# A change to a kernel

A Trainium2 kernel in Tile. Each change is traced through the code before it is run; then its result is given, and at the end why.

## The inputs

From the reference program:

~~~python
D_MODEL = 1024
BATCH = 1
SEQ = 128
DEPTH = 2
DEC_BATCH = 1
DEC_SEQ = 1024
PAST_LEN = 128
GRID_W = 64
N_MIXERS = 2
N_A = (DEPTH + 1) // 2
N_B = DEPTH // 2
HG_HEADS = 8
HG_DK = D_MODEL // HG_HEADS
HG_DV = D_MODEL // HG_HEADS
SCAN_CHUNK = 64
MIX_CHUNK = 128
ROWS_PER_CHUNK = MIX_CHUNK // GRID_W
CM_GROUPS = 8
CM_GROUP_W = D_MODEL // CM_GROUPS
D_FF = 4 * D_MODEL
N_MOD = 6
EPS = 1e-6
kernel_name = "hybrid_hgrn2_chunkmlp_diffusion_step"
_first_inputs = setup_inputs
_narrow_inputs = setup_inputs
~~~

The reference program's inputs, by name, type and shape:

~~~text
x_prompt: float32 [1, 128, 1024]
x_sample: float32 [1, 1024, 1024]
state_hgrn: float32 [1, 1, 2, 8, 128, 128]
c: float32 [1, 1024]
c_ctx: float32 [1024]
ada_w: float32 [2, 1024, 6144]
ada_b: float32 [2, 6144]
norm_mix_g: float32 [2, 1024]
norm_mlp_g: float32 [2, 1024]
mlp_w1: float32 [2, 1024, 4096]
mlp_w2: float32 [2, 4096, 1024]
hgrn_w_in: float32 [1, 1024, 5120]
hgrn_lb_logits: float32 [2, 2, 1024]
hgrn_onorm_g: float32 [1, 8, 128]
hgrn_w_out: float32 [1, 1024, 1024]
cm_w_in: float32 [1, 1024, 2048]
cm_ln_g: float32 [1, 1024]
cm_ln_b: float32 [1, 1024]
cm_w_s: float32 [1, 8, 128, 128]
cm_b_s: float32 [1, 8, 128]
cm_w_out: float32 [1, 1024, 1024]
final_norm_g: float32 [1024]
~~~

## The kernel

This version passes the check below. Parts that the changes do not touch are left out, as marked.

~~~python
from contextlib import ExitStack
import concourse.bass as bass
import concourse.tile as tile
from concourse import mybir
from concourse._compat import with_exitstack
F32 = mybir.dt.float32
F32R = mybir.dt.float32r
U8 = mybir.dt.uint8
AF = mybir.ActivationFunctionType
ALU = mybir.AluOpType
PSUM = bass.MemoryType.PSUM
EPS = 1e-6
T = 1152
NC = 9
TB = 384
NTB = 3
KD = 8
V_NORM_MIX = 0
V_NORM_MLP = 16
V_FINAL = 32
V_LN_G = 40
V_LN_B = 48
V_ONORM = 56
V_LOGIT = 64
V_COND = 96
V_ADA_B = 112
V_COLS = 208
def cut(t, off, dims):
    a = t[:]
    return bass.AP(a.tensor, a.offset + off, [list(a.ap[0])] + [list(d) for d in dims])
# ... lines 31 to 55 left out
):
    nc = tc.nc
    const = ctx.enter_context(tc.tile_pool(name="const", bufs=1))
    big = ctx.enter_context(tc.tile_pool(name="big", bufs=1))
    wpool = ctx.enter_context(tc.tile_pool(name="wpool", bufs=2))
    scr = ctx.enter_context(tc.tile_pool(name="scr", bufs=4))
    psum = ctx.enter_context(tc.tile_pool(name="psum", bufs=4, space=PSUM))
    vec_sb = const.tile([128, V_COLS], F32, name="vec_sb")
    nc.sync.dma_start(out=vec_sb, in_=vecs)
    id_sb = const.tile([128, 128], F32, name="id_sb")
    sel_sb = const.tile([128, 6], F32, name="sel_sb")
    pick = const.tile([128, 4], F32R, name="pick")
    mask_sb = const.tile([128, 5, 32], U8, name="mask_sb")
    ones_d = const.tile([128, 128], F32, name="ones_d")
    ones_h = const.tile([128, 128], F32, name="ones_h")
    eps_sb = const.tile([128, 1], F32, name="eps_sb")
    sc32 = const.tile([128, KD, 32], F32, name="sc32")
    sgc = const.tile([128, KD, 2], F32, name="sgc")
    mod = const.tile([128, 2, 48, 2], F32, name="mod")
    amod = const.tile([128, 4, KD, 2], F32, name="amod")
    lb = const.tile([128, 16], F32, name="lb")
    oml = const.tile([128, 16], F32, name="oml")
    lbm = const.tile([128, 16], F32, name="lbm")
# ... lines 79 to 86 left out
    def alloc_x():
        for k in range(KD):
            t = big.tile([128, T], F32, tag="X", name=f"x{k}", bufs=KD)
            xtiles[k] = t
    def ptile(name):
        return big.tile([128, TB], F32R, tag="P", name=name, bufs=48)
    def stile(name, n=TB):
        return scr.tile([128, n], F32, tag="s", name=name)
    def zps(name):
        return psum.tile([128, TB], F32, tag="z", name=name)
    def gps(name):
        return psum.tile([128, TB], F32, tag="g", name=name, bufs=3)
    def ranges(j):
        return [(0, 128, 0), (128, TB, 1)] if j == 0 else [(0, TB, 1)]
    def tbs(j):
        return slice(j * TB, (j + 1) * TB)
    specs = []
# ... lines 104 to 106 left out
    for part in range(2):
        for p in range(4):
            specs.append((w_out[part, p], [2, 4, 128], nc.vector if part == 0 else nc.gpsimd))
    def mlp_specs(l):
        for b in range(8):
            for n in range(4):
                specs.append((w1[l, 4 * b + n], [KD, 128], nc.gpsimd if b == 0 else nc.vector))
            for p in range(4):
                specs.append((w2[l, b, p], [2, 4, 128], nc.gpsimd if b == 7 else nc.vector))
# ... lines 116 to 124 left out
    wextra = []
    wrot = [0]
    raws = {}
    whl = {}
    wstate = {"load": 0, "split": 0, "use": 0}
    def w_load():
        i = wstate["load"]
        if i >= len(specs):
            return
        src, shape, _ = specs[i]
        raw = wpool.tile([128] + shape, F32, tag="raw", name="wraw", bufs=2)
        nc.sync.dma_start(out=raw, in_=src)
        raws[i] = raw
        wstate["load"] += 1
    def w_split():
        i = wstate["split"]
        if i >= len(specs):
            return
        if wstate["load"] <= i:
            w_load()
        _, shape, eng = specs[i]
        if wextra:
            wrot[0] = (wrot[0] + 1) % 4
            pool, sfx = (wextra[0], "x") if wrot[0] < 2 else (wpool, "")
        else:
            pool, sfx = wpool, ""
        raw = raws.pop(i)
        hi = pool.tile([128] + shape, F32R, tag="wh" + sfx, name="whi")
        lo = pool.tile([128] + shape, F32R, tag="wl" + sfx, name="wlo")
        nc.scalar.activation(hi, raw, AF.Copy)
        eng.tensor_tensor(out=lo, in0=raw, in1=hi.bitcast(F32), op=ALU.subtract)
        whl[i] = (hi, lo)
        wstate["split"] += 1
        while wstate["load"] < min(len(specs), wstate["split"] + (2 if wextra else 1)):
            w_load()
    def w_next():
        i = wstate["use"]
        wstate["use"] += 1
        while wstate["split"] <= i:
            w_split()
        return whl.pop(i)
    def w_ahead(depth=None):
        d = depth if depth is not None else (3 if wextra else 1)
        n = 0
        while wstate["split"] < wstate["use"] + d and n < 2:
            w_split()
            n += 1
    def mm3(ps, wh, wl, act, n, k0=0, k1=None):
        for k in range(k0, n if k1 is None else k1):
            ah, al = act(k)
            nc.tensor.matmul(ps, wh(k), ah, start=(k == 0), stop=False)
            nc.tensor.matmul(ps, wh(k), al, start=False, stop=False)
            nc.tensor.matmul(ps, wl(k), ah, start=False, stop=(k == n - 1))
    def mm_k(ps, w, act):
        mm3(ps, lambda k: w[0][:, k, :], lambda k: w[1][:, k, :], act, KD)
    def mm_p(ps, w, n2, act):
        mm3(ps, lambda k: w[0][:, n2, k, :], lambda k: w[1][:, n2, k, :], act, 4)
    def split(dst_h, dst_l, src, eng):
        nc.scalar.activation(dst_h, src, AF.Copy)
        eng.tensor_tensor(out=dst_l, in0=src, in1=dst_h.bitcast(F32), op=ALU.subtract)
    ada_pool = [wpool, "raw", 2]
    def ada_load(l, s, k0, per):
        pool, tag, bufs = ada_pool
        raw = pool.tile([128, per, 512], F32, tag=tag, name="adar", bufs=bufs)
        kp, k2 = divmod(k0, 2)
        nc.sync.dma_start(out=raw, in_=ada_w[s, kp, :, k2:k2 + per, :])
        return raw
    def ada_gen(slabs, depth=1, tag="n", per=2):
        todo = [(l, s, k0) for l, s in slabs for k0 in range(0, KD, per)]
        bufs = 1 if tag == "n" else 3
        ahead = [ada_load(*t, per) for t in todo[:depth]]
        ps = None
        for i, (l, s, k0) in enumerate(todo):
            yield
            if k0 == 0:
                ps = psum.tile([128, 512], F32, tag=tag, name="adaps", bufs=bufs)
            raw = ahead.pop(0)
            for k2 in range(per):
                kk = k0 + k2
                g = kk % 4
                nc.tensor.matmul(ps[32 * g:32 * g + 32, :], sc32[:, kk, :], raw[:, k2, :],
                                 start=(kk < 4), stop=(kk >= 4))
            if i + depth < len(todo):
                ahead.append(ada_load(*todo[i + depth], per))
            if k0 + per == KD:
                sbs = []
                for hf in range(2):
                    sb = stile("adas", 256)
                    nc.scalar.activation(sb, ps[:, hf * 256:(hf + 1) * 256], AF.Copy)
                    sbs.append(sb)
                yield
                pt = psum.tile([128, 4, 2], F32, tag=tag, name="adapt", bufs=bufs)
                for q in range(4):
                    nc.tensor.matmul(pt[:, q, :], sbs[q // 2][:, (q % 2) * 128:(q % 2 + 1) * 128], sel_sb[:, 0:2],
                                     start=True, stop=True)
                c0 = V_ADA_B + 48 * l + 4 * s
                nc.vector.tensor_tensor(out=mod[:, l, 4 * s:4 * s + 4, :], in0=pt,
                                        in1=vec_sb[:, c0:c0 + 4].unsqueeze(2).to_broadcast([128, 4, 2]), op=ALU.add)
    def ada_vec(l, s0, per, load, bc_tile, part):
        n = 48 - s0
        todo = [(qt, g) for qt in range(4) for g in range(n // per)]
        ahead = [load(*t) for t in todo[:2 // per or 1]]
        bc = None
        for i, (qt, g) in enumerate(todo):
            if g == 0:
                bc = bc_tile()
                for hf in range(2):
                    row = stile("row", 256)
                    nc.sync.dma_start(out=row, in_=crow[qt, hf].to_broadcast([128, 256]))
                    b = bc[:, hf * 256:(hf + 1) * 256]
                    yield
                    nc.scalar.activation(b, row, AF.Sigmoid)
                    nc.vector.tensor_tensor(out=b, in0=b, in1=row, op=ALU.mult)
            raw = ahead.pop(0)
            for p in range(per):
                if p % 2 == 0:
                    yield
                s = s0 + per * g + p
                for c in range(2):
                    acc = mod[:, l, s, c:c + 1] if qt == 0 else part[:, s - s0, c:c + 1]
                    junk = psum.tile([128, 256], F32, tag="g", name="junk", bufs=3)
                    nc.vector.scalar_tensor_tensor(out=junk, in0=raw[:, p], scalar=1.0,
                                                   in1=bc[:, c * 256:(c + 1) * 256],
                                                   op0=ALU.mult, op1=ALU.mult, accum_out=acc)
            j = i + (2 // per or 1)
            if j < len(todo):
                ahead.append(load(*todo[j]))
            if g == n // per - 1:
                c0 = V_ADA_B + 48 * l + s0
                add = part if qt else vec_sb[:, c0:c0 + n].unsqueeze(2).to_broadcast([128, n, 2])
                nc.vector.tensor_tensor(out=mod[:, l, s0:], in0=mod[:, l, s0:], in1=add, op=ALU.add)
    def ada_vec0():
        def load(qt, g):
            raw = wpool.tile([128, 4, 256], F32, tag="raw", name="adav", bufs=2)
            nc.sync.dma_start(out=raw, in_=ada_w0[qt, g])
            return raw
        def bc_tile():
            return psum.tile([128, 512], F32, tag="n", name="bc", bufs=1)
        return ada_vec(0, 16, 4, load, bc_tile, mod[:, 1, 16:, :])
    def ada_vec1(pool):
        part = pool.tile([128, 48, 2], F32, name="part")
        def load(qt, s):
            raw = pool.tile([128, 1, 256], F32, tag="ada", name="adav", bufs=2)
            nc.sync.dma_start(out=raw, in_=ada_w1[qt, s])
            return raw
        def bc_tile():
            return pool.tile([128, 512], F32, tag="bc", name="bc", bufs=1)
        return ada_vec(1, 0, 1, load, bc_tile, part)
    def make_a(i, k0=0, k1=KD):
        l, sub = divmod(i, 2)
        sc = mod[:, l, 24 * sub + 8 + k0:24 * sub + 8 + k1, :]
        g0 = (V_NORM_MIX if sub == 0 else V_NORM_MLP) + 8 * l
        g = vec_sb[:, g0 + k0:g0 + k1].unsqueeze(2).to_broadcast([128, k1 - k0, 2])
        nc.vector.scalar_tensor_tensor(out=amod[:, i, k0:k1], in0=sc, scalar=1.0, in1=g, op0=ALU.add, op1=ALU.mult)
    accs = {}
    sq_pool = [scr, "s", 4]
    def sq_step(j, k, eng=None):
        xs = xtiles[k][:, tbs(j)]
        if j not in accs:
            acc = scr.tile([128, TB], F32, tag="acc", name="acc", bufs=1)
            nc.scalar.activation(acc, xs, AF.Square)
            accs[j] = acc
        else:
            p, tag, n = sq_pool
            sq = p.tile([128, TB], F32, tag=tag, name="sq", bufs=n)
            nc.scalar.activation(sq, xs, AF.Square)
            (eng or (nc.vector if k == 7 else nc.gpsimd)).tensor_tensor(out=accs[j], in0=accs[j], in1=sq, op=ALU.add)
    rstds = {}
    def rms_fin(j, pool=None):
        ss = psum.tile([128, TB], F32, tag="n", name="ss", bufs=1)
        nc.tensor.matmul(ss, ones_d, accs.pop(j), start=True, stop=True)
        r = (pool or scr).tile([128, TB], F32, tag="rstd", name="rstd", bufs=1)
        nc.scalar.activation(r, ss, AF.Sqrt, bias=eps_sb[:, 0:1])
        nc.vector.reciprocal(r, r)
        rstds[j] = r
    H = {}
    def norm_a(i, j, k):
# ... lines 302 to 305 left out
        t = stile("nt")
        hh = ptile("hh")
        for a, b, c in ranges(j):
            sl = slice(j * TB + a, j * TB + b)
            av = amod[:, i, k, c:c + 1]
            bv = mod[:, l, 24 * sub + k, c:c + 1]
            nc.vector.scalar_tensor_tensor(out=t[:, a:b], in0=xtiles[k][:, sl], scalar=av, in1=r[:, a:b],
                                           op0=ALU.mult, op1=ALU.mult)
            nc.scalar.activation(hh[:, a:b], t[:, a:b], AF.Identity, bias=bv)
        return t, hh
    def norm_b(i, j, k, t, hh):
        l, sub = divmod(i, 2)
        hl = ptile("hl")
        for a, b, c in ranges(j):
            bv = mod[:, l, 24 * sub + k, c:c + 1]
            nc.vector.scalar_tensor_tensor(out=hl[:, a:b], in0=t[:, a:b], scalar=bv,
                                           in1=hh[:, a:b].bitcast(F32), op0=ALU.add, op1=ALU.subtract)
        H[k, j] = (hh, hl)
    def norm_gen(i, j, fin=True, k0=0, k1=KD):
        if fin:
# ... lines 326 to 328 left out
        for k in range(k0, k1):
            cur = norm_a(i, j, k)
            if last:
                norm_b(i, j, k - 1, *last)
                yield
            last = cur
        norm_b(i, j, k1 - 1, *last)
        yield
    def drain(g):
        for _ in g:
            pass
    def step(g):
        next(g, None)
    def hact(j):
        return lambda k: H[k, j]
    def resid(l, m, n, j, ps):
        for a, b, c in ranges(j):
            xs = xtiles[n][:, j * TB + a:j * TB + b]
            g = mod[:, l, 8 * m + n, c:c + 1]
            nc.vector.scalar_tensor_tensor(out=xs, in0=ps[:, a:b], scalar=g, in1=xs, op0=ALU.mult, op1=ALU.add)
    def qstep(queue):
        while queue:
            try:
                next(queue[0])
                return True
            except StopIteration:
                queue.pop(0)
        return False
    def qdrain(queue):
        while qstep(queue):
            pass
    def idle():
        return iter(())
    def first_groups(body, pend):
        ws = [w_next()]
        for j in range(NTB):
            for i in range(3):
                if j == 0 and i > 0:
                    ws.append(w_next())
                if i == 0 and j < 2:
                    while len(pend) > 2 - j:
                        qstep(pend)
                body(i, ws[i], j)
                if j == 2 and i > 0:
                    w_split()
                for _ in range(3):
                    qstep(pend)
                if j == 1 and i == 2:
                    qdrain(pend)
    def tail_groups(bodies, make_norm, per_step, lag, per_w):
        queue = []
        for j in range(NTB):
            for n, body in enumerate(bodies):
                if j and n == lag:
                    queue.append(make_norm(j - 1))
                body(j)
                for _ in range(per_step):
                    qstep(queue)
                if j == 0 and n == 0:
                    w_ahead()
                if j == NTB - 1 and n >= per_w and n % per_w == 0:
                    w_split()
        queue.append(make_norm(NTB - 1))
        return queue
    with tc.manual_schedule():
        l0 = vec_sb[:, V_LOGIT:V_LOGIT + 16]
        l1 = vec_sb[:, V_LOGIT + 16:V_LOGIT + 32]
        nc.vector.tensor_tensor(out=lbm, in0=l0, in1=l1, op=ALU.max)
        nc.vector.tensor_tensor(out=lb, in0=l0, in1=lbm, op=ALU.subtract)
        nc.vector.tensor_tensor(out=oml, in0=l1, in1=lbm, op=ALU.subtract)
        nc.scalar.activation(lb, lb, AF.Exp)
        nc.scalar.activation(oml, oml, AF.Exp)
        nc.vector.tensor_tensor(out=oml, in0=oml, in1=lb, op=ALU.add)
        nc.vector.reciprocal(lbm, oml)
        nc.vector.tensor_tensor(out=lb, in0=lb, in1=lbm, op=ALU.mult)
        nc.vector.tensor_scalar(out=oml, in0=lb, scalar1=-1.0, scalar2=1.0, op0=ALU.mult, op1=ALU.add)
        alloc_x()
        nc.sync.dma_start(out=sel_sb, in_=sel)
        nc.vector.tensor_copy(pick, sel_sb[:, 2:6])
        for k in range(KD):
            nc.sync.dma_start(out=xtiles[k][:, tbs(0)], in_=xT[k, :, tbs(0)])
        zp0 = {}
        with tc.tile_pool(name="start", bufs=14, reuse_waits="tile") as sp:
            ada_pool[:] = [sp, "ada", 14]
            def steps(g, n):
                for _ in range(n):
                    step(g)
            def loads(j):
                for k in range(KD):
                    nc.sync.dma_start(out=xtiles[k][:, tbs(j)], in_=xT[k, :, tbs(j)])
            def squares(j, eng):
                for k in range(KD):
                    sq_step(j, k, eng)
            ada = ada_gen([(0, 2), (0, 0)], depth=8, tag="g")
            step(ada)
            w_load()
            loads(1)
            ada2 = ada_gen([(0, 3), (0, 1)], depth=8, tag="g")
            step(ada2)
            w_load()
            nc.sync.dma_start(out=id_sb, in_=ident)
            loads(2)
            squares(0, nc.vector)
            rms_fin(0, sp)
            steps(ada, 10)
            make_a(0, 0, 4)
            w_split()
            w0 = w_next()
            drain(norm_gen(0, 0, False, 0, 4))
            squares(1, nc.vector)
            def z0_half(j, k0, k1):
                if j not in zp0:
                    zp0[j] = zps("zps")
                mm3(zp0[j], lambda k: w0[0][:, k, :], lambda k: w0[1][:, k, :], hact(j), KD, k0, k1)
            z0_half(0, 0, 4)
            steps(ada2, 5)
# ... lines 445 to 449 left out
            drain(ada2)
            ada_pool[:] = [wpool, "raw", 2]
            drain(norm_gen(0, 0, False, 4, 8))
            z0_half(0, 4, 8)
        for k, _ in enumerate(norm_gen(0, 1, False, 4, 8)):
            sq_step(2, 2 * k, nc.gpsimd)
            sq_step(2, 2 * k + 1, nc.gpsimd)
        def start_norms():
            for _ in range(10):
                yield
            for _ in norm_gen(0, 2):
                yield
            mk = stile("mk", 160)
            nc.sync.dma_start(out=mk, in_=masks)
            nc.vector.tensor_copy(mask_sb.rearrange("p l t -> p (l t)"), mk)
            yield
        pend0 = start_norms()
        OG = {}
        ogt = {}
        with tc.tile_pool(name="gla", bufs=1, reuse_waits="tile") as gla:
            def z_groups(h):
                st = {}
                def silu(dst):
                    def f(j, ps):
                        s = stile("sig")
                        nc.scalar.activation(s, ps, AF.Sigmoid)
                        nc.vector.tensor_tensor(out=dst[:, tbs(j)], in0=ps, in1=s, op=ALU.mult)
                    return f
                def vtok(vt):
                    def f(j, ps):
                        s = stile("vT")
                        nc.scalar.activation(s, ps, AF.Copy)
                        return lambda: vtr(vt, j, s)
                    return f
                def vtr(vt, j, s):
                    tp = gps("vtp")
                    for c in range(3):
                        nc.tensor.transpose(tp[:, c * 128:(c + 1) * 128], s[:, c * 128:(c + 1) * 128], id_sb)
                    nc.scalar.activation(vt[:, 3 * j:3 * j + 3, :], tp.rearrange("p (c v) -> p c v", v=128), AF.Copy)
                def gate(F, d):
                    def f(j, ps):
                        Fs = F[:, d, tbs(j)]
                        nc.scalar.activation(Fs, ps, AF.Sigmoid)
                        nc.gpsimd.tensor_scalar(out=Fs, in0=Fs, scalar1=oml[:, 8 * d + h:8 * d + h + 1],
                                                scalar2=lb[:, 8 * d + h:8 * d + h + 1], op0=ALU.mult, op1=ALU.add)
                    return f
                evs = {}
                def begin(sect):
                    w = w_next()
                    if sect == 4:
                        og = big.tile([128, T], F32, tag="X", name=f"og{h}", bufs=KD)
                        ogt[h] = og
                        st["og"] = og
                        ev = silu(og)
                    elif sect == 3:
                        st["v"] = gla.tile([128, NC, 128], F32, tag="vtok", name="vtok", bufs=2)
                        ev = vtok(st["v"])
                    elif sect == 0:
                        st["q"] = gla.tile([128, T], F32, tag="q", name="q")
                        ev = silu(st["q"])
                    else:
                        if sect == 1:
                            st["F"] = gla.tile([128, 2, T], F32, tag="F", name="F")
                        ev = gate(st["F"], sect - 1)
                    evs[sect] = (w, ev)
                if h == 0:
                    st["v"] = gla.tile([128, NC, 128], F32, tag="vtok", name="vtok", bufs=2)
                    evs[3] = (w0, vtok(st["v"]))
                    seq = [(3, 0), (0, 0), (3, 1), (0, 1), (3, 2), (0, 2)]
                    seq += [(sect, j) for sect in (1, 2, 4) for j in range(NTB)]
                else:
                    seq = [(sect, j) for sect in (4, 3, 0, 1, 2) for j in range(NTB)]
                post = None
                for sect, j in seq:
                    if sect not in evs:
                        begin(sect)
                    w, ev = evs[sect]
                    if h == 0 and sect == 3 and j < 2:
                        ps = zp0[j]
                        if j == 1:
                            z0_half(1, 4, 8)
                    else:
                        ps = zps("zps")
                        mm_k(ps, w, hact(j))
                    if post:
                        post()
                    post = ev(j, ps)
                    if (j == 0 and h + j + (sect in (1, 2, 4)) > 0) or (h == 0 and sect == 3 and j == 2):
                        w_ahead()
                    yield st
                if post:
                    post()
            order = [(0, 0), (1, 2), (0, 1), (1, 1), (0, 2), (1, 0)]
            def gla_gen(h, st):
                q, F, vt, og = st["q"], st["F"], st["v"], st["og"]
                K = gla.tile([128, 2, T], F32, tag="K", name="K")
                Q = gla.tile([128, 2, T], F32, tag="Q", name="Q")
                A = gla.tile([128, NC, 128], F32, tag="A", name="A")
                A32 = gla.tile([128, NC, 32], F32, tag="A32", name="A32")
                TT = gla.tile([128, T + T // 2], F32, tag="TT", name="TT")
                for j in range(NTB):
                    nc.gpsimd.tensor_scalar(out=K[:, :, tbs(j)], in0=F[:, :, tbs(j)], scalar1=-1.0, scalar2=1.0,
                                            op0=ALU.mult, op1=ALU.add)
                ks = gla.tile([128, T], F32, tag="km", name="ks", bufs=2)
                nc.vector.tensor_tensor(out=ks, in0=K[:, 0, :], in1=K[:, 1, :], op=ALU.add)
                nc.vector.tensor_tensor(out=Q[:, 0, :], in0=q, in1=F[:, 1, :], op=ALU.mult)
                nc.vector.tensor_tensor(out=Q[:, 1, :], in0=q, in1=F[:, 0, :], op=ALU.mult)
                def kmix(hh):
                    return cut(K, 0, [[2 * hh, T // (2 * hh)], [T + hh, 2], [1, hh]])
                def kview(km, hh):
                    return km.rearrange("p (b two i) -> p b two i", two=2, i=hh)
                def blocks(name, lhs, cs, m, rhs):
                    ps = psum.tile([128, len(cs), m], F32, tag="g", name=name, bufs=3)
                    for i, c in enumerate(cs):
                        for b in range(128 // m):
                            t0 = c * 128 + m * b
                            nc.tensor.matmul(ps[m * b:m * b + m, i, :], lhs[:, t0:t0 + m], rhs(c, b),
                                             start=True, stop=True)
                    return ps
                def spread(ps, cs, m):
                    for b in range(128 // m):
                        nc.scalar.activation(A[m * b:m * b + m, cs, m * (b ^ 1):m * (b ^ 1) + m],
                                             ps[m * b:m * b + m], AF.Copy)
                km = gla.tile([128, T], F32, tag="km", name="km", bufs=2)
                nc.scalar.activation(kview(km, 1), kmix(1), AF.Copy)
                yield
                yield
                ps = blocks("aps", ks, range(NC), 32, lambda c, b: q[:, c * 128 + 32 * b:c * 128 + 32 * b + 32])
                nc.scalar.activation(A32, ps, AF.Copy)
                yield
                Tcur, t0c = F, 0
                hh = 1
                for lev in range(7):
                    nb = T // (2 * hh)
                    n = T // hh
                    Tn, t0n = TT, (0 if lev % 2 == 0 else T)
                    if lev < 5:
                        pss = [blocks("lps", km, range(NC), 32, lambda c, b: cut(
                            Q, c * 128 + 32 * b, [[2 * hh, 16 // hh], [T + hh, 2], [1, hh]]))]
                    else:
                        pss = [blocks("lps", km, cs, hh, lambda c, b: Q[:, 1 - b % 2, c * 128 + hh * (b ^ 1):
                                                                        c * 128 + hh * (b ^ 1) + hh])
                               for cs in ([range(NC)] if lev == 5 else [range(5), range(5, NC)])]
                    nc.gpsimd.tensor_tensor(out=cut(Tn, t0n, [[1, n]]), in0=cut(Tcur, t0c, [[2, n]]),
                                            in1=cut(Tcur, t0c + 1, [[2, n]]), op=ALU.mult)
                    nc.vector.tensor_tensor(out=kmix(hh), in0=kview(km, hh),
                                            in1=cut(Tcur, t0c + 1, [[2, nb], [n - 1, 2], [0, hh]]), op=ALU.mult)
                    if lev < 6:
                        km = gla.tile([128, T], F32, tag="km", name="km", bufs=2)
                        nc.scalar.activation(kview(km, 2 * hh), kmix(2 * hh), AF.Copy)
                    q0 = cut(Q, 0, [[2 * hh, nb], [1, hh]])
                    q1 = cut(Q, T + hh, [[2 * hh, nb], [1, hh]])
                    nc.vector.tensor_tensor(out=q0, in0=q0, in1=cut(Tcur, t0c + n + 1, [[2, nb], [0, hh]]), op=ALU.mult)
                    nc.vector.tensor_tensor(out=q1, in0=q1, in1=cut(Tcur, t0c, [[2, nb], [0, hh]]), op=ALU.mult)
                    if lev < 5:
                        nc.vector.copy_predicated(A32, mask_sb[:, lev:lev + 1, :].to_broadcast([128, NC, 32]), pss[0])
                    elif lev == 5:
                        spread(pss[0], slice(0, NC), 32)
                        for b in range(4):
                            nc.scalar.activation(A[32 * b:32 * b + 32, :, 32 * b:32 * b + 32],
                                                 A32[32 * b:32 * b + 32], AF.Copy)
                    else:
                        spread(pss[0], slice(0, 5), 64)
                        spread(pss[1], slice(5, NC), 64)
                    Tcur, t0c = Tn, t0n
                    hh *= 2
                    yield
                S = []
                for d in range(2):
                    Sd = gla.tile([128, 8, 128], F32, tag="km", name=f"S{d}", bufs=2)
                    S.append(Sd)
                    nc.sync.dma_start(out=Sd[:, 0 if d == 0 else 7, :], in_=state[d, h])
                for part in range(2):
                    for d, j in order[3 * part:3 * part + 3]:
                        tp = gps("ktp")
                        for c in range(3):
                            t0 = (3 * j + c) * 128
                            nc.tensor.transpose(tp[:, c * 128:(c + 1) * 128], K[:, d, t0:t0 + 128], id_sb)
                        nc.scalar.activation(K[:, d, tbs(j)], tp, AF.Copy)
                    yield
                for part in range(2):
                    for d, j in order[3 * part:3 * part + 3]:
                        ups = gps("ups")
                        cs = [3 * j + c for c in range(3)]
# ... lines 634 to 650 left out
                def o_part(j):
                    ops = gps("ops")
                    for c in range(3):
# ... lines 654 to 657 left out
                        if ci > 0:
                            nc.tensor.matmul(o, S[0][:, ci - 1, :], Q[:, 1, tk], start=False, stop=False)
                            nc.tensor.matmul(o, S[1][:, ci - 1, :], Q[:, 0, tk], start=False, stop=True)
                    ogs = og[:, tbs(j)]
                    nc.scalar.activation(cut(TT, j * TB, [[1, TB]]), ops, AF.Square)
                    nc.vector.scalar_tensor_tensor(out=ogs, in0=ops, scalar=vec_sb[:, V_ONORM + h:V_ONORM + h + 1],
                                                   in1=ogs, op0=ALU.mult, op1=ALU.mult)
# ... lines 665 to 670 left out
                ss = psum.tile([128, n4], F32, tag="g", name="oss", bufs=3)
                for b in range(4):
                    nc.tensor.matmul(ss[32 * b:32 * b + 32], ones_h[:, 0:32], cut(TT, b * n4, [[1, n4]]),
                                     start=True, stop=True)
                r = stile("orstd", n4)
                nc.scalar.activation(r, ss, AF.Sqrt, bias=eps_sb[:, 0:1])
                nc.vector.reciprocal(r, r)
                rh = scr.tile([128, n4], F32R, tag="s", name="rh")
                rl = scr.tile([128, n4], F32R, tag="s", name="rl")
                split(rh, rl, r, nc.vector)
                yield
                yield
                for b in range(4):
                    rp = psum.tile([128, n4], F32, tag="g", name="orp", bufs=3)
                    lhs = pick[:, b:b + 1].to_broadcast([128, 128])
                    nc.tensor.matmul(rp, lhs, rh, start=True, stop=False)
                    nc.tensor.matmul(rp, lhs, rl, start=False, stop=True)
                    ogs = og[:, b * n4:(b + 1) * n4]
                    nc.vector.tensor_tensor(out=ogs, in0=ogs, in1=rp, op=ALU.mult)
                    if b % 2:
                        yield
            def split_og(h, j):
                oh = ptile("oh")
                ol = ptile("ol")
                split(oh, ol, ogt[h][:, tbs(j)], nc.gpsimd)
                OG[h, j] = (oh, ol)
            def out_group(part, w, np_, n2, j):
                ps = zps("wops")
                mm_p(ps, w, n2, lambda k: OG[4 * part + k, j])
                resid(0, 2, 2 * np_ + n2, j, ps)
            ada = ada_vec0()
            cur = idle()
            prev = idle()
            slot = 0
            for h in range(8):
                for st in z_groups(h):
                    step(prev)
                    step(cur)
                    if h > 0 and slot % 4 != 3:
                        step(ada)
                    if h == 0:
                        for _ in range(5):
                            step(pend0)
                    slot += 1
                drain(prev)
                prev, cur = cur, gla_gen(h, st)
                step(cur)
            drain(ada)
            make_a(1)
            for j in range(NTB):
                for h in range(4):
                    split_og(h, j)
            alloc_x()
            for k in range(4):
                nc.sync.dma_start(out=xtiles[k], in_=xT[k])
            for np_ in range(3):
                w = w_next()
                for n2 in range(2):
                    for j in range(NTB):
                        out_group(0, w, np_, n2, j)
                        if j == 0 and n2 == 0:
                            w_ahead()
                        step(prev)
                        step(cur)
                        if np_ == 1 and n2 == 0:
                            for h in range(4, 7):
                                split_og(h, j)
                            if j == 2:
                                for k in range(4, 7):
                                    nc.sync.dma_start(out=xtiles[k], in_=xT[k])
            drain(prev)
            drain(cur)
            for j in range(NTB):
                split_og(7, j)
            nc.sync.dma_start(out=xtiles[7], in_=xT[7])
        rest = ctx.enter_context(tc.tile_pool(name="rest", bufs=2, reuse_waits="tile"))
        wextra.append(rest)
        sq_pool[:] = [rest, "sq", 3]
        w = w_next()
        for n2 in range(2):
            for j in range(NTB):
                out_group(0, w, 3, n2, j)
                w_ahead()
        ws = {}
        def wo_body(np_, n2):
            def f(j):
                if np_ not in ws:
                    ws[np_] = w_next()
                out_group(1, ws[np_], np_, n2, j)
                sq_step(j, 2 * np_ + n2)
            return f
        pend = tail_groups([wo_body(p, n2) for p in range(4) for n2 in range(2)], lambda j: norm_gen(1, j), 1, 3, 2)
        def mlp(l, pend, make_norm, yp, ada):
            hid = {}
            def a_body(n, w, j):
                ps = zps("aps1")
                mm_k(ps, w, hact(j))
                rl = stile("rl")
                nc.scalar.activation(rl, ps, AF.Relu)
                sq = stile("sqh")
                nc.scalar.activation(sq, rl, AF.Square)
                hh = yp.tile([128, TB], F32R, tag="Y", name="hidh")
                hl = yp.tile([128, TB], F32R, tag="Y", name="hidl")
                split(hh, hl, sq, nc.vector)
                hid[n % 4, j] = (hh, hl)
            def b_body(w, np_, n2, j):
                ps = zps("bps")
                mm_p(ps, w, n2, lambda k: hid[k, j])
                resid(l, 5, 2 * np_ + n2, j, ps)
            step(ada)
            for blk in range(8):
                if blk == 0:
# ... lines 783 to 786 left out
                for n in todo:
                    w = w_next()
                    for j in range(NTB):
                        a_body(n, w, j)
                        if j == 0:
                            w_ahead()
                        step(ada)
                if blk < 7:
                    for np_ in range(4):
                        w = w_next()
                        for n2 in range(2):
                            for j in range(NTB):
                                b_body(w, np_, n2, j)
                                if j == 0 and n2 == 0:
                                    w_ahead()
                                step(ada)
                else:
                    ws = {}
                    def t_body(np_, n2):
                        def f(j):
                            if np_ not in ws:
                                ws[np_] = w_next()
                            b_body(ws[np_], np_, n2, j)
                            sq_step(j, 2 * np_ + n2)
                        return f
                    drain(ada)
                    if l == 0:
                        make_a(2)
                        make_a(3)
                    return tail_groups([t_body(p, n2) for p in range(4) for n2 in range(2)], make_norm, 1, 3, 2)
        with tc.tile_pool(name="y0", bufs=24, reuse_waits="tile") as yp:
            with tc.tile_pool(name="adap", bufs=1, reuse_waits="tile") as ap:
                pend = mlp(0, pend, lambda j: norm_gen(2, j), yp, ada_vec1(ap))
        def gmlp(gm, pend):
            v = gm.tile([128, NC, 1024], F32, name="v")
# ... lines 822 to 824 left out
            for half in range(2):
                ws = [w_next()]
                for c in range(NC):
                    j, o = divmod(c, 3)
                    ps = psum.tile([128, 512], F32, tag="z", name="vps")
                    for k in range(KD):
                        if len(ws) <= k // 2:
                            ws.append(w_next())
                        wh, wl = ws[k // 2]
                        ah = H[k, j][0][:, o * 128:(o + 1) * 128]
# ... lines 835 to 837 left out
                        nc.tensor.matmul(ps, al, wh[:, k % 2, :], start=False, stop=(k == KD - 1))
                        if c == NC - 1 and k % 2 == 1 and k < KD - 1:
                            w_split()
                    nc.scalar.activation(v[:, c, half * 512:(half + 1) * 512], ps, AF.Gelu_apprx_tanh)
                    if half == 0 and c < 6:
                        for _ in range(4):
                            qstep(pend)
# ... lines 845 to 847 left out
                        if c == 5:
                            qdrain(pend)
                    if half == 1 and o == 2:
                        ln(gm, v, j)
            return v
        def ln(gm, v, j):
            mv = gm.tile([128, 3, 2], F32, tag="mv", name="mv", bufs=1)
            for i in range(3):
                bs = gm.tile([128, 2, 6], F32, tag="bs", name="bs", bufs=1)
# ... lines 857 to 859 left out
            rs = gm.tile([128, 3], F32, tag="lnr", name="lnr", bufs=1)
# ... lines 861 to 867 left out
        def s_load(gm, g):
            wsg = gm.tile([128, 128], F32, tag="wsg", name="wsg", bufs=2)
            nc.sync.dma_start(out=wsg, in_=w_s[g])
            bsg = gm.tile([128, 128], F32, tag="bsg", name="bsg", bufs=2)
            nc.sync.dma_start(out=bsg, in_=b_s[g:g + 1, :].to_broadcast([128, 128]))
            sw[g] = (wsg, bsg)
        def gmlp2(gm, v):
            US = {}
            c3 = "p (c t) -> p c t"
            def spatial(g, j, u, wsg, bias):
                sp = gps("sps")
                for c in range(3):
                    nc.tensor.matmul(sp[:, c * 128:(c + 1) * 128], v[:, 3 * j + c, g * 128:(g + 1) * 128], wsg,
                                     start=True, stop=True)
                s = stile("s")
                nc.vector.scalar_tensor_tensor(out=s.rearrange(c3, t=128), in0=sp.rearrange(c3, t=128),
                                               scalar=vec_sb[:, V_LN_G + g:V_LN_G + g + 1],
                                               in1=bias.unsqueeze(1).to_broadcast([128, 3, 128]),
                                               op0=ALU.mult, op1=ALU.add)
                us = v[:, 3 * j:3 * j + 3, g * 128:(g + 1) * 128]
                nc.vector.tensor_tensor(out=us, in0=s.rearrange(c3, t=128), in1=u.rearrange(c3, t=128), op=ALU.mult)
            def us_split(g, j):
                uh = ptile("uh")
                ul = ptile("ul")
                src = v[:, 3 * j:3 * j + 3, g * 128:(g + 1) * 128]
                nc.scalar.activation(uh.rearrange(c3, t=128), src, AF.Copy)
                eng = nc.gpsimd if g % 4 == 3 else nc.vector
                eng.tensor_tensor(out=ul.rearrange(c3, t=128), in0=src, in1=uh.bitcast(F32).rearrange(c3, t=128),
                                  op=ALU.subtract)
                US[g, j] = (uh, ul)
            for g in range(8):
# ... lines 899 to 903 left out
                for j in range(NTB):
# ... lines 905 to 908 left out
                    if j == 0:
                        w_ahead()
                        rps = psum.tile([128, 128], F32, tag="g", name="rowsum", bufs=3)
# ... lines 912 to 918 left out
            def o_body(n, w, j):
                ps = zps("cops")
                mm_k(ps, w, lambda k: US[k, j])
                resid(1, 2, n, j, ps)
# ... lines 923 to 931 left out
            def t_body(i):
                def f(j):
                    if i not in ws:
                        ws[i] = w_next()
                    o_body(4 + i, ws[i], j)
                    if j > 0:
                        sq_step(j, i)
                    sq_step(j, 4 + i)
                return f
            return tail_groups([t_body(i) for i in range(4)], lambda j: norm_gen(3, j), 2, 1, 1)
        lnb = const.tile([128, KD], F32, name="lnb")
        nc.vector.tensor_scalar(out=lnb, in0=vec_sb[:, V_LN_B:V_LN_B + 8], scalar1=128.0, scalar2=None, op0=ALU.mult)
        with tc.tile_pool(name="gm", bufs=1, reuse_waits="tile") as gm:
            v = gmlp(gm, pend)
            pend = gmlp2(gm, v)
        def final_gen(j):
            rms_fin(j)
            yield
            r = rstds.pop(j)
            for k in range(KD):
                y = stile("y")
                nc.vector.scalar_tensor_tensor(out=y, in0=xtiles[k][:, tbs(j)],
                                               scalar=vec_sb[:, V_FINAL + k:V_FINAL + k + 1], in1=r,
                                               op0=ALU.mult, op1=ALU.mult)
                nc.sync.dma_start(out=yT[k, :, tbs(j)], in_=y)
                yield
        with tc.tile_pool(name="y1", bufs=24, reuse_waits="tile") as yp:
# ... lines 959 to 961 left out
    def f(a):
        return np.ascontiguousarray(a)
    def cols(a):
        return a.reshape(-1, 128).T
# ... lines 966 to 999 left out
_OUTS = [("yT", (KD, 128, T)), ("new_state", (2, 8, 128, 128))]
def kernel(**inputs):
# ... lines 1002 to 1006 left out
    args = [nc.dram_tensor(n, a.shape, mybir.dt.from_np(a.dtype), kind="ExternalInput").ap() for n, a in arrays.items()]
    for n, shape in _OUTS:
        args.append(nc.dram_tensor(n, shape, F32, kind="ExternalOutput").ap())
# ... lines 1010 to 1015 left out
~~~

## The check

Each version is built for the chip and then run in the instruction-level simulator with its race detector on. The run must end, and the outputs must be finite and agree with the reference within bounds. A version can fail by a data race, a semaphore race, a deadlock, NaN or inf, wrong values, a read of memory that it has not written, or a refusal by the build. The simulator fills memory that was never written with NaN and refuses most reads of bytes that still belong to an earlier tile. Tile gives a tile its slot at its first write; tiles of one tag take their slots in the order in which the code first writes them, while other ready work may be reordered; a deadlock over slots is found when the kernel is built. The race detector takes semaphore waits and drains, with what follows from them, as order. Queue order serves between TensorE's matmuls and transposes, except in the row-tile case below; on another engine it does not order a compute instruction's write after an earlier compute instruction's read, whatever the distance. It also counts as data races, when nothing orders them, two engines on one PSUM bank and 32-partition quadrant, reads included; two matmuls from different row tiles of one tiling mode into one bank and quadrant; and two Pool instructions in which different Q7 cores both read or both write the same 16 partitions, the cores being counted from each operand's start partition. A wait on an engine's compute instruction covers its earlier compute instructions. Most reads of SBUF or PSUM bytes last written under another tensor's name are refused, padding included.

## Change 1, to the kernel above

~~~diff
--- before.py
+++ after.py
@@ -220,7 +220,7 @@
                 c0 = V_ADA_B + 48 * l + 4 * s
                 nc.vector.tensor_tensor(out=mod[:, l, 4 * s:4 * s + 4, :], in0=pt,
                                         in1=vec_sb[:, c0:c0 + 4].unsqueeze(2).to_broadcast([128, 4, 2]), op=ALU.add)
-    def ada_vec(l, s0, per, load, bc_tile, part):
+    def ada_vec(l, s0, per, load, bc_tile, part, junk_tile):
         n = 48 - s0
         todo = [(qt, g) for qt in range(4) for g in range(n // per)]
         ahead = [load(*t) for t in todo[:2 // per or 1]]
@@ -242,8 +242,7 @@
                 s = s0 + per * g + p
                 for c in range(2):
                     acc = mod[:, l, s, c:c + 1] if qt == 0 else part[:, s - s0, c:c + 1]
-                    junk = psum.tile([128, 256], F32, tag="g", name="junk", bufs=3)
-                    nc.vector.scalar_tensor_tensor(out=junk, in0=raw[:, p], scalar=1.0,
+                    nc.vector.scalar_tensor_tensor(out=junk_tile(), in0=raw[:, p], scalar=1.0,
                                                    in1=bc[:, c * 256:(c + 1) * 256],
                                                    op0=ALU.mult, op1=ALU.mult, accum_out=acc)
             j = i + (2 // per or 1)
@@ -253,14 +252,14 @@
                 c0 = V_ADA_B + 48 * l + s0
                 add = part if qt else vec_sb[:, c0:c0 + n].unsqueeze(2).to_broadcast([128, n, 2])
                 nc.vector.tensor_tensor(out=mod[:, l, s0:], in0=mod[:, l, s0:], in1=add, op=ALU.add)
-    def ada_vec0():
+    def ada_vec0(junk_tile):
         def load(qt, g):
             raw = wpool.tile([128, 4, 256], F32, tag="raw", name="adav", bufs=2)
             nc.sync.dma_start(out=raw, in_=ada_w0[qt, g])
             return raw
         def bc_tile():
             return psum.tile([128, 512], F32, tag="n", name="bc", bufs=1)
-        return ada_vec(0, 16, 4, load, bc_tile, mod[:, 1, 16:, :])
+        return ada_vec(0, 16, 4, load, bc_tile, mod[:, 1, 16:, :], junk_tile)
     def ada_vec1(pool):
         part = pool.tile([128, 48, 2], F32, name="part")
         def load(qt, s):
@@ -269,7 +268,9 @@
             return raw
         def bc_tile():
             return pool.tile([128, 512], F32, tag="bc", name="bc", bufs=1)
-        return ada_vec(1, 0, 1, load, bc_tile, part)
+        def junk_tile():
+            return psum.tile([128, 256], F32, tag="g", name="junk", bufs=3)
+        return ada_vec(1, 0, 1, load, bc_tile, part, junk_tile)
     def make_a(i, k0=0, k1=KD):
         l, sub = divmod(i, 2)
         sc = mod[:, l, 24 * sub + 8 + k0:24 * sub + 8 + k1, :]
@@ -384,7 +385,7 @@
                 body(j)
                 for _ in range(per_step):
                     qstep(queue)
-                if j == 0 and n == 0:
+                if j == 0 and n < 2:
                     w_ahead()
                 if j == NTB - 1 and n >= per_w and n % per_w == 0:
                     w_split()
@@ -546,6 +547,7 @@
                 Q = gla.tile([128, 2, T], F32, tag="Q", name="Q")
                 A = gla.tile([128, NC, 128], F32, tag="A", name="A")
                 A32 = gla.tile([128, NC, 32], F32, tag="A32", name="A32")
+                spare[:] = [cut(A, 0, [[1, 256]]), cut(A32, 0, [[1, 256]])]
                 TT = gla.tile([128, T + T // 2], F32, tag="TT", name="TT")
                 for j in range(NTB):
                     nc.gpsimd.tensor_scalar(out=K[:, :, tbs(j)], in0=F[:, :, tbs(j)], scalar1=-1.0, scalar2=1.0,
@@ -692,13 +694,14 @@
             def split_og(h, j):
                 oh = ptile("oh")
                 ol = ptile("ol")
-                split(oh, ol, ogt[h][:, tbs(j)], nc.gpsimd)
+                split(oh, ol, ogt[h][:, tbs(j)], nc.vector if h % 2 else nc.gpsimd)
                 OG[h, j] = (oh, ol)
             def out_group(part, w, np_, n2, j):
                 ps = zps("wops")
                 mm_p(ps, w, n2, lambda k: OG[4 * part + k, j])
                 resid(0, 2, 2 * np_ + n2, j, ps)
-            ada = ada_vec0()
+            spare = []
+            ada = ada_vec0(lambda: spare[0] if slot % 15 < 7 else spare[1])
             cur = idle()
             prev = idle()
             slot = 0
@@ -706,32 +709,35 @@
                 for st in z_groups(h):
                     step(prev)
                     step(cur)
-                    if h > 0 and slot % 4 != 3:
+                    if h > 0 and slot % 15 in (2, 3, 4, 5, 6, 9, 10, 11, 12, 13, 14):
                         step(ada)
                     if h == 0:
                         for _ in range(5):
                             step(pend0)
+                    if h == 7 and slot % 15 > 12:
+                        for hh in range(4):
+                            split_og(hh, slot % 15 - 13)
                     slot += 1
                 drain(prev)
                 prev, cur = cur, gla_gen(h, st)
                 step(cur)
             drain(ada)
             make_a(1)
-            for j in range(NTB):
-                for h in range(4):
-                    split_og(h, j)
+            for h in range(4):
+                split_og(h, 2)
             alloc_x()
             for k in range(4):
                 nc.sync.dma_start(out=xtiles[k], in_=xT[k])
-            for np_ in range(3):
+            for np_ in range(4):
                 w = w_next()
-                for n2 in range(2):
+                for n2 in range(2 if np_ < 3 else 1):
                     for j in range(NTB):
                         out_group(0, w, np_, n2, j)
                         if j == 0 and n2 == 0:
                             w_ahead()
                         step(prev)
-                        step(cur)
+                        if j < 2 or n2 == 0 or np_ == 2:
+                            step(cur)
                         if np_ == 1 and n2 == 0:
                             for h in range(4, 7):
                                 split_og(h, j)
@@ -745,12 +751,11 @@
             nc.sync.dma_start(out=xtiles[7], in_=xT[7])
         rest = ctx.enter_context(tc.tile_pool(name="rest", bufs=2, reuse_waits="tile"))
         wextra.append(rest)
+        wrot[0] = 3
         sq_pool[:] = [rest, "sq", 3]
-        w = w_next()
-        for n2 in range(2):
-            for j in range(NTB):
-                out_group(0, w, 3, n2, j)
-                w_ahead()
+        for j in range(NTB):
+            out_group(0, w, 3, 1, j)
+            w_ahead()
         ws = {}
         def wo_body(np_, n2):
             def f(j):
~~~

### Trace

1. The diff, hunk by hunk.
 - `ada_vec`/`ada_vec0`/`ada_vec1`: the throw-away output of the accumulating product comes from `junk_tile()`. `ada_vec1` keeps the PSUM tag "g"; `ada_vec0` gets a lambda.
 - `tail_groups`: `if j == 0 and n < 2: w_ahead()`, which was `n == 0`. It touches tags wh/wl, whx/wlx, raw and the `wstate` counters, for every caller.
 - `gla_gen`: `spare[:]` holds 256-column views of A and A32.
 - `split_og`: odd heads subtract on VectorE.
 - Head loop: new ada slots; `split_og` of heads 0 to 3, j = 0 and 1, moves into h = 7, slots 13 and 14 (tag P).
 - Out loop: np_ = 3, n2 = 0 moves inside the gla pool; `step(cur)` is thinned.
 - `wrot[0] = 3`; the leftover loop runs only n2 = 1.

2. Size and legality of the spare views. A is 9*128 = 1152 columns and A32 is 9*32 = 288, so 256 fits in both. Inputs are `raw[:, p]` (SBUF) and `bc` (PSUM), output SBUF. That is one PSUM tensor input, inside the limit the Trainium skill's PSUM page gives for VectorE. Legal.

3. Does junk destroy live data in A or A32? Each head has 15 slots. `gla_gen` runs to its first yield at creation. Slot 0 does nothing, slot 1 writes A32, slots 2 to 8 run levels 0 to 6. Level 5 (slot 7) copies A32 into A's diagonal and spreads 32-blocks; level 6 (slot 8) spreads 64-blocks. Junk goes to A in slots 2 to 6, and those writes cover every block of A afterwards. Junk goes to A32 in slots 9 to 14, after its printed last read in slot 7. No live value is lost.

4. Can the new A, now first written at slot 2 instead of 7, meet reads of the previous head's A still to come? `o_part` is partly left out. Its printed lines read `Q[:, 1, tk]`, and Q has one slot that the next `gla_gen` rewrites in its creation step. The `o_part` calls therefore likely precede that step, which precedes slot 2. No printed line reads A outside them.

5. Does `drain(ada)` write through `spare` later on? Each qt has 2 + 8*2 = 18 yields, so 72 in all and 73 resumes. Eleven slots per head over h = 1..7 give 77. Six heads give 66, and the seventh resume of h = 7 falls in slot 10. The drain finds nothing.

6. Tag "raw", two slots: at most one ada tile and one weight tile are outstanding. An ada tile loaded at slot 14 with a new qt is last read at slot 5 of the next head, before the second following weight is split at slot 6. Loaded at 11, it is last read at slot 2, before the split at slot 3. No cycle arises.

7. Tag P, 48 slots, full of H during `z_groups`. At h = 7 section 2 is last: slot 12 is j = 0, slot 13 is j = 1, slot 14 is j = 2. By slot 13 the matmuls for j = 0 and 1 are issued, which frees 32 tiles against 8 wanted. Heads 0 to 3 are finished, since prev and cur are 5 and 6. `split_og(h, 2)` still comes before the `xT` loads that take the og slots. Sound.

8. The out loop. np_ = 3, n2 = 0 updates x6, loaded at np_ = 1, j = 2. `step(cur)` runs 5+5+6+3 = 19 times against 18 before, then a drain follows. `w` of np_ = 3 stays live for n2 = 1.

9. Weight slots after `wrot[0] = 3`. Call that weight i; i and i+1 sit in wpool. The next splits are i+2 and i+3 in rest (wrot 0, 1), i+4 and i+5 in wpool (2, 3), then rest again. With two slots per pool, weight m always takes the slot of m−4. So splitting m is safe where every use of m−4 comes earlier in the code.

10. The first `tail_groups` caller, `wo_body`: two bodies share a weight. With U = i+1, after n = 0 use = U+1 and `w_ahead` splits up to U+3, whose predecessor U−1 = i is finished. At n = 1 use is unchanged, so the bound `split < use + 3` adds nothing. `t_body` in `mlp` has the same shape.

11. The gmlp caller differs: `tail_groups([t_body(i) for i in range(4)], ..., 2, 1, 1)`, one weight per body through `ws[i] = w_next()`, kept for j = 0, 1, 2. At n = 0, use = U+1, and splitting reaches index U+3 at most. At n = 1 body 1 takes U+1, so use = U+2, and the new call tests `split < U+5`. If split = U+4, index U+4 is split. If split was only U+1 before the n = 0 call, two go there and two here (`n < 2`), and U+4 is reached too.

12. Could unseen lines 923 to 931 avoid this by filling `ws`? They are left out. Filling more than `ws[0]` would already make the old n = 0 call ask for U+4, and that version builds; with none or one filled, use is U+2 at n = 1. Weights remain, because `mlp` for l = 1 follows.

13. Where does U+4 go? The four slots of wpool and rest hold U to U+3, all read again at j = 1 and j = 2. Its `hi` write, `nc.scalar.activation(hi, raw, AF.Copy)`, must await release of U, whose last reader is body 0 at j = 2. The old schedule split U+4 only at j = 2, n = 1, just after that reader.

14. Does the delay turn into a cycle? Inside `tc.manual_schedule()` ScalarE keeps the written order, so it stops at that activation. The `lo` subtract on VectorE waits on `hi`, so VectorE stops ahead of the `resid` of j = 0, n = 2. Tag z has four slots. Between lie j = 0 n = 2, 3, j = 1 n = 0..3 and then j = 2 n = 0: seven groups. TensorE fills four at most and stalls for a `resid` behind the blocked subtract. The release of U never comes: a cycle over slots.

15. Weighing: the spare buffers, early splits and moved group close. The `n < 2` call closes for the two-bodies-per-weight callers and fails for the gmlp tail, on every schedule, since the order of first writes is fixed by the code. The forecast is a deadlock over the weight slots, found at build.

Verdict before the run: it deadlocks (chance of passing: 4 in 100).

### Result

The version deadlocked.

~~~text
DeadlockException: Deadlock detected!
Tile wraw_19364 (needed by I-19365, InstDMACopy from kernel.py::136) is waiting for a slot of tag 'raw' of pool 'wpool' (bufs=2); all of that tag's slots are held by wraw_19237, wraw_19328.
Tile whi_19360 (needed by I-19362, InstActivation from kernel.py::154) is waiting for a slot of tag 'wh' of pool 'wpool' (bufs=2); all of that tag's slots are held by whi_19057, whi_19324.
If the tiles on a line above must be live at the same time, raise bufs= for their tag or give some of them another tag.
  line 1015, in kernel: with tile.TileContext(nc) as tc:
~~~

## Trying a fix

Steps 11 to 14 found this fault. `whi_19360` is weight U+4, which the `n < 2` call splits; it waits in `wpool` for a `wh` slot, held by `whi_19057` and `whi_19324`. `wraw_19364` then waits for `raw`. `per_w` tells the callers apart.

~~~diff
--- before.py
+++ after.py
@@ -386,5 +386,5 @@
                 for _ in range(per_step):
                     qstep(queue)
-                if j == 0 and n < 2:
+                if j == 0 and n < per_w:
                     w_ahead()
                 if j == NTB - 1 and n >= per_w and n % per_w == 0:
~~~

The gmlp tail passes `per_w` = 1, so its only early call is again at n = 0 and U+4 waits for the `w_split` after body 0 at j = 2. The other two callers pass 2 and keep both calls, bounded at U+3, whose slot's earlier weight is finished. The risk left is a fault that this deadlock hid: a race over the spare views of A and A32, or a slot of tag P or raw in the left-out lines. Chance of passing: 85 in 100.

The patched version passed the check.

The run confirms that dropping the gmlp tail's second `w_ahead` removes the deadlock; the patched version was not run on a chip. It cures the fault and gives up only that early split for gmlp. No run tested the other hunks alone. The forecast's "after body 0 at j = 2" is loose: `n >= per_w` puts that `w_split` after body 1. The feared second fault did not show.

## Why change 1 failed

Rule, from the code and the message: a split ahead is safe where the last reader of its slot's earlier weight comes earlier in the code; where that reader comes later, it deadlocks if the reader needs work that stands behind the split. The original `n == 0` protected gmlp, whose bodies each take a weight of their own.

What closes the cycle differs from step 14. ScalarE's order stops at the `hi` activation of U+4. The j = 0 Square of k = 7 lies behind it and feeds the k == 7 add on VectorE, which comes ahead of the j = 1 `resid`s. During j = 1 `norm_gen(3, 0)` is stepped, and its `rms_fin(0)` (the call is likely in left-out lines) has an `ss` matmul that needs that add, so TensorE's order stops there. Even without it, tag z, four slots, would fill with the groups of j = 1. Either way U's last matmul group, at j = 2, n = 0, cannot start.

On a chip. The build stops while the instructions are being ordered, so no program exists and nothing reaches a chip.

The trace in hindsight. The forecast of a deadlock was right. Steps 11 and 13 decided it. Step 14 is false in one link: "The `lo` subtract on VectorE waits on `hi`". U+4 is the first weight of the next `mlp`, and `mlp_specs` gives `nc.gpsimd if b == 0`. VectorE instead stops at the k == 7 add of `sq_step(0, 7)`, after the `resid`s of n = 2 and 3, so the step's count of seven groups starts too early. It also misses the `ss` matmul of `rms_fin(0)`. The cycle still closes.

Step 15's "on every schedule, since the order of first writes is fixed by the code" is too strong: that order only makes U+4 wait for U, and the cycle also needs later work to stay behind the split on some engine. Step 12 reasoned around left-out lines, and the patched version, which drops only the gmlp tail's n = 1 call, bears it out. Step 4 rested on `o_part`, partly left out; the patched version keeps the A and A32 views and passes.

To carry over. When a shared helper prefetches more weights, count for every caller how many weights are live per pass, and check each split ahead: if the last reader of the slot that it takes comes later in the code, follow whether that reader needs anything that stands behind the split. Here one weight per body and two bodies per weight gave different answers.
